# A change to a kernel

A Trainium2 kernel in raw Bass. Each change is traced through the code before it is run; then its result is given, and at the end why.

## The inputs

From the reference program:

~~~python
D_MODEL = 2048
BATCH = 1
SEQ = 256
DEPTH = 2
DEC_BATCH = 8
DEC_SEQ = 1
PAST_LEN = 2048
PAGE_SIZE = 128
N_A_LAYERS = DEPTH // 2
N_B_LAYERS = DEPTH - N_A_LAYERS
RMS_EPS = 1e-6
D_POOL = D_MODEL
POOL_WINDOWS = (2, 4, 8, 16)
N_POOL_GROUPS = len(POOL_WINDOWS)
POOL_GROUP_DIM = D_POOL // N_POOL_GROUPS
POOL_STATE = max(POOL_WINDOWS) - 1
HEAD_DIM = 128
DIL_PATTERNS = ((128, 1), (512, 4), (2048, 16))
N_DIL_GROUPS = len(DIL_PATTERNS)
HEADS_PER_GROUP = D_MODEL // 256
N_KV_HEADS = HEADS_PER_GROUP // 2
KV_DIM = N_KV_HEADS * HEAD_DIM
DIL_BLOCK = 128
MAX_WINDOW = max(w for w, _ in DIL_PATTERNS)
N_MEM = 256
MEM_HEADS = 4
MEM_HEAD_DIM = 128
MEM_DIM = MEM_HEADS * MEM_HEAD_DIM
D_FF = -(-8 * D_MODEL // (3 * 256)) * 256
kernel_name = 'yoco_pool_dilated_mem_decoder_step'
~~~

The reference program's inputs, by name, type and shape:

~~~text
x_prompt: float32 [1, 256, 2048]
x_sample: float32 [8, 1, 2048]
mem_prompt: float32 [1, 256, 2048]
state_pool: float32 [1, 8, 15, 2048]
cache_win_k: float32 [8, 2048, 4, 128]
cache_win_v: float32 [8, 2048, 4, 128]
cache_mem_k: float32 [2, 8, 256, 4, 128]
cache_mem_v: float32 [2, 8, 256, 4, 128]
norm_mix: float32 [2, 2048]
norm_mem_q: float32 [2, 2048]
norm_mem_kv: float32 [2, 2048]
norm_ffn: float32 [2, 2048]
pool_w_in: float32 [1, 2048, 2048]
pool_w_group: float32 [1, 4, 512, 512]
pool_scale: float32 [1, 2048]
pool_w_out: float32 [1, 2048, 2048]
norm_kv: float32 [2048]
w_k_shared: float32 [2048, 512]
w_v_shared: float32 [2048, 512]
dil_w_q: float32 [1, 2048, 3072]
dil_w_o: float32 [1, 1024, 2048]
mem_w_q: float32 [2, 2048, 512]
mem_w_k: float32 [2, 2048, 512]
mem_w_v: float32 [2, 2048, 512]
mem_w_o: float32 [2, 512, 2048]
ffn_w_gate: float32 [2, 2048, 5632]
ffn_w_up: float32 [2, 2048, 5632]
ffn_w_down: float32 [2, 5632, 2048]
norm_final: float32 [2048]
~~~

## The kernel

This version passes the check below. Parts that the changes do not touch are left out, as marked.

~~~python
from contextlib import ExitStack
import numpy as np
import concourse.bass as bass
from concourse import mybir
F32 = mybir.dt.float32
F32R = mybir.dt.float32r
ALU = mybir.AluOpType
ACT = mybir.ActivationFunctionType
AX = mybir.AxisListType
P = 128
D = 2048
DC = D // P
TP = 256
TS = 8
T = TP + TS
# ... lines 16 to 20 left out
NG = 3
# ... lines 22 to 25 left out
NST = 15
# ... lines 27 to 29 left out
BLK = 2048
NSPLIT = 4
PARTS = (16, 16, 12)
GAIN = {"memkv": (0, 16), "mix": (32, 48), "memq": (64, 80), "ffn": (96, 112), "kv": (128,), "final": (144,),
# ... lines 34 to 46 left out
N0, G0 = {}, {}
# ... lines 48 to 59 left out
for _l in range(2):
    CACHED += [((f"mk{_l}", i), s) for i, s in enumerate((9, 10, 5, 9))]
    CACHED += [((f"mv{_l}", i), s) for i, s in enumerate((0, 1, 2, 3))]
# ... lines 63 to 72 left out
KT0 = {"m0": 0, "m1": TS}
STORED = [64, 64, 128, 128, 192, 192]
GAINS_IN = 16 * 7
XHI = {"memkv0": 0, "mix0": 1}
XS0 = {"memq0": 0, "ffn0": 16, "kv": 32, "mix1": 48, "memq1": 64, "ffn1": 80}
# ... lines 78 to 84 stand in the diff
    with ctx:
        def sb(name, shape, dt=F32):
            return ctx.enter_context(nc.sbuf_tensor(name, shape, dt))
        def sem(name):
            return ctx.enter_context(nc.semaphore(name))
# ... lines 90 to 94 left out
        raw = sb("raw", [P, NSPLIT, BLK])
        kx = sb("kx", [P, 2 * BLK])
        x = sb("x", [P, DC, T])
        with nc.sbuf_tensor("xs", [P, DC, 2, T], F32R) as xs:
            pass
        xs_flat = sb("xs_flat", [P, DC * 2 * T])
        with nc.sbuf_tensor("hA", [P, 8, 2, T], F32R) as hA:
# ... lines 102 to 105 left out
        att = sb("att", [P, 16 * T])
# ... lines 107 to 112 left out
        ident = sb("ident", [P, P])
        ones = sb("ones", [P, P])
        gains = sb("gains", [P, 176])
        R = sb("R", [P, T])
        Rc = sb("Rc", [P, 3])
        ssq = sb("ssq", [P, 2, T])
        eps = sb("eps", [P, 1])
        small = sb("small", [P, 32])
        ssqc = sb("ssqc", [P, 6])
        memT = kx[:, :].rearrange("p (m t) -> p m t", m=DC)
        tmp = sb("tmp", [P, 2360])
        qd = att[:, 0:12 * T].rearrange("p (a g h t) -> p a g h t", a=2, g=NG, h=2)
        qm = att[:, 0:4 * T].rearrange("p (h t) -> p h t", h=NH_MEM)
        NJ = P + 1
        def sample_keys():
            return kx[:, 0:TS * NG * NJ].rearrange("p (g b j) -> p g b j", g=NG, b=TS)
        def sample_values_at(kv, g, b):
            if kv == KVH - 1:
                home, at = xs_flat, 1152 + g * 1024
            elif g == 0:
                home, at = (kx, TS * NG * NJ) if b < TS - 1 else (tmp, 2064 - (TS - 1) * P)
            else:
                home, at = ((mKT[:, 0].rearrange("p h t -> p (h t)"), mV[:, 0].rearrange("p c k -> p (c k)"))[g - 1], 0)
            return home, at + b * P
        rows_in, rows_turned = kx[:, 0:NG * MEMD], kx[:, NG * MEMD:2 * NG * MEMD]
        k_turned = nc.dram_tensor("k_turned", (NG * MEMD, TS * P), F32, kind="Internal").ap()
        def KTm(b):
            home, at = ((kx, 0), (att, 4 * T), (kx, BLK), (hA_flat, 8 * T))[b // 2]
            return home[:, at + (b % 2) * 1024:at + (b % 2 + 1) * 1024].rearrange("p (h j) -> p h j", h=NH_MEM)
        QzD = att[:, 3168:3552].rearrange("p (k g b c) -> p k g b c", k=KVH, g=NG, b=TS)
        QzM = att[:, 3936:4064].rearrange("p (b h c) -> p b h c", b=TS, h=NH_MEM)
# ... lines 144 to 146 left out
        UP = TP + 16
        U, Ta, Tb = (tmp[:, i * 2 * UP:(i + 1) * 2 * UP].rearrange("p (m t) -> p m t", m=2) for i in range(3))
        wsum = tmp[:, 6 * UP:6 * UP + 128].rearrange("p (m b) -> p m b", m=DC)
        ut = kv_flat[:, 1024:1536].rearrange("p (m t) -> p m t", m=DC)
        ut_rows = kv_flat[:, 1536:2048]
# ... lines 152 to 157 stand in the diff
        zF = xs_flat[:, 0:16 * T].rearrange("p (j m t) -> p j m t", j=8, m=2)
        gain_rows = att[:, 2048:2304]
        VT = att[:, 2048:2048 + 4 * T].rearrange("p (h t) -> p h t", h=KVH)
        S = tmp[:, 0:1152]
        def scores_of(h):
# ... lines 163 to 167 left out
        PsDf = att[:, 3552:3552 + NG * NJ]
        PsD = PsDf.rearrange("p (g j) -> p g j", g=NG)
        PTzD = att[:, 3940:4036].rearrange("p (g b c) -> p g b c", g=NG, b=TS)
        OsD = att[:, 4036:4164]
# ... lines 172 to 174 left out
        stdc = sb("stdc", [P, 3])
        sq = sb("sq", [P, 2, T])
        Vsm = sq[0:TS, :, :].rearrange("p m t -> p (m t)")[:, 0:MEMD]
        sq_flat = sq[:, :, :].rearrange("p m t -> p (m t)")
        Vrep = sq_flat[:, 0:MEMD]
        scales = tmp[:, 2064:2320].rearrange("p (i q) -> p i q", i=2)
        PsM = sq[:, :, 0:TP]
        acc = ctx.enter_context(nc.psum_tensor("acc", [P, 4, 512], F32))
        ab = ctx.enter_context(nc.psum_tensor("ab", [P, 4, 512], F32))
# ... lines 184 to 187 left out
        turned = sem("turned")
# ... lines 189 to 193 left out
        stat_ready, std_ready = sem("stat_ready"), sem("std_ready")
# ... lines 195 to 197 left out
        sq_ready, sq_added = sem("sq_ready"), sem("sq_added")
# ... lines 199 to 206 left out
        kt_ready, kt_free = sem("kt_ready"), sem("kt_free")
        qz_ready = sem("qz_ready")
        v_used = sem("v_used")
        cached_in = [sem(f"cached_in{i}") for i in range(15)]
# ... lines 211 to 216 stand in the diff
        stored = [sem("stored0"), sem("stored1")]
        out_done = sem("out_done")
        side_turned, side_free = sem("side_turned"), sem("side_free")
        vs_done = sem("vs_done")
# ... lines 221 to 272 left out
        def raw_as(slot, nk):
            return raw[:, slot, :].rearrange("p (k c) -> p k c", k=nk)
        def cached(key, j=0):
# ... lines 276 to 286 left out
            if key[0][0] == "m":
                home, at = {5: (hA_flat, 8 * T), 9: (kv_flat, 0), 10: (kx, BLK)}.get(s, (xs_flat, s * BLK))
                return home[:, at:at + BLK]
            raise KeyError(key)
        def load_cached(eng, key):
# ... lines 292 to 295 left out
            elif key == ("x", 0):
                eng.dma_start(cached(key), a["x_prompt"][0, 0:P, :]).then_inc(done, 16)
            elif key == ("x", 1):
                eng.dma_start(cached(key), a["x_prompt"][0, P:2 * P, :]).then_inc(done, 16)
            elif kind == "x":
                eng.dma_start(cached(key), a["x_sample"][:, 0, :].rearrange("b (h c) -> (b h) c", h=2)).then_inc(done, 16)
            elif kind == "state":
                rows = a["state_pool"][0].rearrange("b t c -> (b t) c")
                for j in range(2):
                    eng.dma_start(cached(key, j)[0:TS * NST, :], rows[:, 1024 * j:1024 * (j + 1)]).then_inc(done, 16)
            elif kind[0] == "m":
# ... lines 307 to 311 left out
        def landed(eng, n, half, more=0):
            eng.wait_ge(raw_in[n % NSPLIT][half], more * 4 + 16 * (n // NSPLIT + 1))
        def half_block(buf, n, half):
            return buf[:, n % NSPLIT, half * BLK // 2:(half + 1) * BLK // 2]
        def by_columns(n):
            name = [p for p, nb, _ in PHASES if nb and N0[p] <= n][-1]
            return name in ("grp", "mo0", "mo1", "f0d2", "f1d2", "doa", "dob")
# ... lines 319 to 326 stand in the diff
            return rows, dst[:, 1024 * j:1024 * (j + 1)], src, Rc[0:rows, c:c + 1]
        block = ctx.enter_context(nc.Block())
        @block.sync
        def _(eng):
            def load_block(n):
# ... lines 332 to 355 left out
            def cols(w, k0, nk, c):
# ... lines 357 to 366 left out
            while n < NBLOCKS:
                name = [p for p, nb, _ in PHASES if nb and N0[p] <= n][-1]
                if name in in_loop and n == N0[name]:
# ... lines 370 to 372 left out
                    if name[2] == "g":
                        loop_blocks(name, turns, per, lambda i, j: cols(
                            a["ffn_w_gate" if j < 2 else "ffn_w_up"][l], 8 * (j % 2), 8, i * 256 + f0 * P))
                    else:
                        loop_blocks(name, turns, per, lambda i, j: cols(
# ... lines 378 to 381 left out
                n += 1
                if n == NSPLIT:
                    load_cached(eng, ("x", 0))
                if n == NSPLIT + 2:
                    load_cached(eng, ("x", 2))
# ... lines 387 to 399 stand in the diff
            following = counter()
            def hi_half(n, half, more=0):
                landed(eng, n, half, more)
                nc.scalar.activation(half_block(whi, n, half), half_block(raw, n, half), ACT.Copy).then_inc(hi_ready, 1)
            def hi(n, more=0):
                for half in range(2):
                    hi_half(n, half, more)
            def upto(n):
                while at[0] <= min(n, NBLOCKS - 1):
                    hi(at[0])
                    at[0] += 1
            def root(k, width=T, cols=0):
                eng.wait_ge(stat_ready, k)
                if width:
                    last = nc.scalar.activation(std[:, 0:width], ab[:, 3, 0:width], ACT.Sqrt, bias=eps[:, :], scale=1.0 / D)
# ... lines 415 to 421 stand in the diff
                following(eng, nb_ready)
                for out, in_, b, d in parts:
                    last = nc.scalar.activation(out, in_, ACT.Exp, bias=small[:, b:b + 1], scale=SCALE,
                                                accum_out=small[:, d:d + 1])
                last.then_inc(e_ready, 1)
            def side_copy(k, out):
                eng.wait_ge(side_turned, k + 1)
                rows, width = out.shape
                nc.scalar.copy(out, ab[0:rows, 0:2, :].rearrange("p b c -> p (b c)")[:, 0:width]).then_inc(side_free, 1)
# ... lines 431 to 435 left out
            def squares(gen, j, g):
                q = SQ0[gen]
                eng.wait_ge(acc_free, g + 1)
                if j > 1 or j and q:
                    eng.wait_ge(sq_added, 8 * q + j - 1)
                nc.scalar.activation((sq if j else ssq)[:, :, :], x[:, 2 * j:2 * j + 2, :], ACT.Square).then_inc(sq_ready, 1)
# ... lines 442 to 456 left out
            def memory_keys_turned(l, b):
                eng.wait_ge(kt_ready, KT0[f"m{l}"] + b + 1)
                src = ab[:, 0:2, :] if b < 4 else acc[:, 2 * (G0[f"mq{l}"] % 2):2 * (G0[f"mq{l}"] % 2) + 2, :]
# ... lines 460 to 469 left out
            def mem_attention(l):
# ... lines 471 to 476 left out
                def samples_exp(q):
                    softmax_exp([(PsM[:, q, :], acc[:, sc + q, 0:TP], 16 + q, 20 + q)])
# ... lines 479 to 532 left out
            eng.dma_start(ident[:, :], a["c_ident"]).then_inc(ident_in, 16)
# ... lines 534 to 538 left out
            eng.wait_ge(turned, TURN0["memload0"] + 2)
# ... lines 540 to 566 left out
            nc.scalar.activation(stdc[:, 0:2], ssqc[:, 0:2], ACT.Sqrt, bias=eps[:, :], scale=1.0 / D).then_inc(std_ready, 1)
# ... lines 568 to 588 left out
            for gi in range(4):
                upto(N0["grp"] + gi + 2)
                for j in range(2):
# ... lines 592 to 594 left out
                    for m in range(2):
                        c = GAIN["scale"][0] + 4 * gi + 2 * j + m
                        last = nc.scalar.activation(zF[:, 2 * gi + j, m, :], acc[:, 2 * (g % 2) + m, 0:T], ACT.Copy, scale=gains[:, c:c + 1])
# ... lines 598 to 613 left out
            for m in range(0, DC, 2):
# ... lines 615 to 621 left out
            def dil_exp(h):
                c = 2 * (h == NH - 1)
                softmax_exp([(part, part, c + i, 4 + c + i) for i, part in enumerate(scores_of(h))])
# ... lines 625 to 634 left out
            def last_scales(h):
                eng.wait_ge(inverse_ready, h - 5)
                for i in range(2):
                    d = 12 + 2 * (h == NH - 1) + i
                    last = nc.scalar.activation(scales[:, i, :], ident[:, :], ACT.Copy, scale=small[:, d:d + 1])
# ... lines 640 to 666 left out
            high_items("ffn1", 1)
            ffn(1)
            for j in range(8):
                upto(N0["f1d2"] + 3 * (j // 2) + 4)
                squares("final", j, G0["f1d2"] + j)
# ... lines 672 to 678 stand in the diff
                rows, dst, src, r = output_item(k)
                nc.scalar.activation(dst, src, ACT.Copy, scale=r).then_inc(y_out[1], 1)
        @block.tensor
        def _(eng):
            mm = nc.tensor.matmul
# ... lines 684 to 689 left out
            def products(out, s, col, tile, first, last):
                hi_, lo_ = tile
                w_hi, w_lo = whi[:, s, col:col + P], wlo[:, s, col:col + P]
                mm(out, w_hi, hi_, start=first, stop=False)
                mm(out, w_hi, lo_, start=False, stop=False)
                return mm(out, w_lo, hi_, start=False, stop=last)
# ... lines 696 to 704 left out
            def pair_item(n, g, nb, tile, ready=None, nmore=0, gmore=0, width=T, after_first=None, halves=None):
                item_free(g, gmore)
                for i in range(nb):
                    for k in range(8):
                        if k % 4 == 0:
                            block_ready(n + i, k // 4, nmore)
                        if ready is not None:
                            ready(8 * i + k)
                        for m in range(2):
                            last = products(acc[:, 2 * (g % 2) + m, 0:width], (n + i) % NSPLIT, k * 256 + m * P,
# ... lines 715 to 721 left out
            def pair_phase(name, items, nb, tile, ready=None, width=T, after_first=None):
                for j in range(items):
                    pair_item(N0[name] + nb * j, G0[name] + j, nb, tile, ready if j == 0 else None, width=width,
                              after_first=after_first if j == 0 else None)
            def pair_loop(name, turns, items, tile, ready=None):
                with eng.Fori(0, turns) as i:
                    for j in range(items):
                        pair_item(N0[name] + 2 * j, G0[name] + j, 2, tile, ready if j == 0 else None,
                                  nmore=2 * items * i, gmore=items * i)
            def quad_item(n, g, nb, tile, ready, after_first=None):
                for i in range(nb):
                    block_ready(n + i, 1)
                    for m in range(4):
                        if i == 0 and m % 2 == 0:
                            item_free(g + m // 2)
                        for k in range(4):
                            if m == 0 and ready is not None:
                                ready(4 * i + k)
                            last = products(acc[:, 2 * ((g + m // 2) % 2) + m % 2, 0:T], (n + i) % NSPLIT,
# ... lines 741 to 743 left out
            def value_phase(name, tile, ready, after=None, after_block=0):
                n, g = N0[name], G0[name]
                item_free(g)
                for i in range(4):
                    s = (n + i) % NSPLIT
                    for k in range(4):
                        if k % 2 == 0:
                            eng.wait_ge(hi_ready, 2 * (n + i) + k // 2 + 1)
                        if ready is not None:
                            ready(4 * i + k)
                        w_hi = whi[:, s, k * 512:(k + 1) * 512]
                        for c in range(2):
                            x_hi, x_lo = (part[:, c * P:(c + 1) * P] for part in (tile or xtile)(4 * i + k))
                            mm(acc[:, 2 * (g % 2) + c, :], x_hi, w_hi, start=i == k == 0, stop=False)
                            mm(acc[:, 2 * (g % 2) + c, :], x_lo, w_hi, start=False, stop=False)
                    for k in range(4):
# ... lines 760 to 762 left out
                        for c in range(2):
                            x_hi = (tile or xtile)(4 * i + k)[0][:, c * P:(c + 1) * P]
                            last = mm(acc[:, 2 * (g % 2) + c, :], x_hi, w_lo, start=False, stop=i == 3 and k == 3)
# ... lines 766 to 769 left out
            def side_turn(k, parts):
                if k:
                    eng.wait_ge(side_free, k)
                for rows, j, n, src in parts:
                    last = nc.tensor.transpose(ab[0:rows, j // 4, (j % 4) * P:(j % 4) * P + n],
                                               src, ident[0:src.shape[0], 0:src.shape[0]])
                last.then_inc(side_turned, 1)
            def turn_item(g, parts):
                item_free(g)
                for rows, j, n, src in parts:
                    last = nc.tensor.transpose(acc[0:rows, 2 * (g % 2) + j // 4, (j % 4) * P:(j % 4) * P + n],
                                               src, ident[0:src.shape[0], 0:src.shape[0]])
                last.then_inc(turned, 1)
            def row_statistics(k, d, samples):
                eng.wait_ge(diag_ready, d)
                for c in range(2):
                    last = mm(ab[:, 3, c * P:(c + 1) * P], ones[:, :], sq_flat[:, c * P:(c + 1) * P], start=True, stop=True)
                if samples:
                    last = mm(ab[:, 3, TP:T], ones[:, :], ssq[:, 0, 0:TS], start=True, stop=True)
                last.then_inc(stat_ready, 1)
            def statistics(gen):
                q = SQ0[gen]
# ... lines 792 to 803 stand in the diff
                sc, vo = 2 * (g % 2), 2 * ((g + 1) % 2)
                def scores(h):
                    eng.wait_ge(acc_free, g + h // 2 + 1)
                    if h == 0:
                        eng.wait_ge(kt_free, k0 + 4)
                    if h >= 2:
                        eng.wait_ge(e_ready, E0[f"m{l}"] + h - 1)
                    for q in range(2):
                        last = mm(ab[:, h % 2, q * TP:(q + 1) * TP], qm[:, h, q * P:(q + 1) * P], mKT[:, l, h, :],
                                  start=True, stop=True)
                    last.then_inc(s_ready, 1)
                def turn_probabilities(h):
                    following(eng, p_ready)
                    for k in range(2):
                        for q in range(2):
                            last = nc.tensor.transpose(ab[:, 2, k * TP + q * P:k * TP + (q + 1) * P],
                                                       Pm[:, h % 2, q, k * P:(k + 1) * P], ident[:, :])
                    last.then_inc(t_ready, 1)
                def weigh(h):
# ... lines 823 to 825 left out
                    out = acc[:, vo + 1, 0:TP] if h % 2 else ab[:, 3, 0:TP]
                    for k in range(2):
                        last = mm(out, mV[:, l, k, h * P:(h + 1) * P], PTm[:, k, :], start=k == 0, stop=k == 1)
                    last.then_inc(o_ready, 1)
                def turn_keys(b):
# ... lines 831 to 834 left out
                    elif b:
                        eng.wait_ge(kt_free, k0 + b)
                    rows = cached(key).rearrange("p (b k c) -> p b k c", b=2, k=2)
                    for h in range(NH_MEM):
                        for k in range(2):
                            j = 2 * h + k
                            dst = (ab[:, j // 4] if b < 4 else acc[:, sc + j // 4])[:, (j % 4) * P:(j % 4 + 1) * P]
                            last = nc.tensor.transpose(dst, rows[:, b % 2, k, h * P:(h + 1) * P], ident[:, :])
                    last.then_inc(kt_ready, 1)
                def sample_scores(q):
                    eng.wait_ge(qz_ready, l + 1)
                    eng.wait_ge(kt_free, k0 + TS)
                    for h in range(NH_MEM):
                        for b in range(4 * q, 4 * q + 4):
                            r = 32 * (b % 4)
                            last = mm(acc[r:r + NH_MEM, sc + q, 0:TP], QzM[:, b, h, :], KTm(b)[:, h, :],
# ... lines 851 to 853 left out
                def turn_samples(q):
                    following(eng, p_ready)
                    for k in range(2):
                        last = nc.tensor.transpose(ab[:, q, k * P:(k + 1) * P], PsM[:, q, k * P:(k + 1) * P], ident[:, :])
                    last.then_inc(t_ready, 1)
                def sample_values(q, between=None):
# ... lines 860 to 862 left out
                    for k in range(2):
                        for h in range(NH_MEM):
                            for b in range(4 * q, 4 * q + 4):
                                rows = cached((f"mv{l}", b // 2)).rearrange("p (b k c) -> p b k c", b=2, k=2)
                                r = 32 * (b % 4)
                                last = mm(acc[r:r + NH_MEM, vo + q, 0:P], PTzM[:, k, b, h, :],
                                          rows[:, b % 2, k, h * P:(h + 1) * P], start=k == h == 0, stop=k == 1 and h == NH_MEM - 1)
# ... lines 870 to 873 left out
                def turn_outputs(q):
                    following(eng, os_ready)
                    nc.tensor.transpose(ab[:, q, TP:TP + P], Os[:, q, :], ident[:, :]).then_inc(t_ready, 1)
# ... lines 877 to 927 left out
            def dil_out(h):
# ... lines 929 to 931 left out
                mm(ab[:, head_bank(h), P:TP], V[:, 1, v], PT[:, TP:TP + P], start=False, stop=True).then_inc(o_ready, 1)
# ... lines 933 to 950 left out
            def dil_sample_values(kv):
                following(eng, pt_ready)
                eng.wait_ge(*((values_landed, 64 * (kv + 1)) if kv < KVH - 1 else (last_values, 48)))
                for g in range(NG):
                    for q in range(2):
                        for i in range(4):
                            b = 4 * q + i
                            home, at = sample_values_at(kv, g, b)
# ... lines 959 to 961 left out
            def dil_turn_outputs(kv):
                following(eng, os_ready)
                nc.tensor.transpose(ab[:, sample_bank(kv), P:2 * P], OsD, ident[:, :]).then_inc(t_ready, 1)
# ... lines 965 to 975 left out
            def last_head_out(h):
# ... lines 977 to 979 left out
                mm(ab[:, head_bank(h), P:TP], V[:, 1, v], PT[:, TP:TP + P], start=False, stop=True).then_inc(last_out, 1)
# ... lines 981 to 988 left out
            def second_products(i, k0, k1):
# ... lines 990 to 993 left out
                for m in range(2 * (i % 2), 2 * (i % 2) + 2):
                    for k in range(k0, k1):
                        last = products(acc[:, 2 * (g % 2) + m % 2, 0:T], n % NSPLIT, k * 512 + m * P, htile(4 + k), k == 0, k == 3)
# ... lines 997 to 1026 left out
            for i in range(12):
                mm(acc[:, 3, 0:P], ones[:, :], ones[:, :], start=True, stop=True)
# ... lines 1029 to 1033 left out
            def keep_busy(n):
                for _ in range(n):
                    mm(ab[:, 3, 0:P], ones[:, :], ones[:, :], start=True, stop=True)
# ... lines 1037 to 1040 left out
            nc.tensor.transpose(ab[:, 0, 0:P], gain_rows[:, 0:P], ident[:, :])
            nc.tensor.transpose(ab[:, 0, P:P + 48], gain_rows[0:48, P:2 * P], ident[0:48, 0:48]).then_inc(gains_turned, 1)
            cached_landed(eng, ("mem", 1))
            item_free(G0["memload1"])
            for m in range(8):
                last = nc.tensor.transpose(acc[:, m // 4, (m % 4) * P:(m % 4 + 1) * P],
                                           cached(("mem", 1))[:, m * P:(m + 1) * P], ident[:, :])
                if m % 4 == 3:
                    last.then_inc((first_turned, turned)[m // 4], 1)
# ... lines 1050 to 1078 left out
            def turn_output(k):
                c, j = divmod(k, 2)
                g = G0["y"] + k
                eng.wait_ge(y_ready, 4 * j + 4)
                if k < 2:
# ... lines 1084 to 1096 stand in the diff
                    g_, d_ = f"f{l}g{part}", f"f{l}d{part}"
                    turns = PARTS[part] // 2
                    if part == 0:
                        pair_item(N0[g_], G0[g_], 2, xtile, xs_wait(f"ffn{l}"), after_first=lambda: statistics(f"ffn{l}"))
                        pair_item(N0[g_] + 2, G0[g_] + 1, 2, xtile)
# ... lines 1102 to 1109 left out
                    else:
                        for q in range(4):
                            if l == 1 and q == 3:
                                turn_output(2)
# ... lines 1114 to 1122 left out
            def turn_shared(k, of, g):
                eng.wait_ge(acc_free, g + 2)
                side_turn(SIDE[k], [(P, 4 * c + h, P, of[:, h, c * P:(c + 1) * P]) for c in range(2) for h in range(KVH)])
            def turn_shared_samples(k, of):
                side_turn(SIDE[k] + 1, [(TS, h, P, of[:, h, TP:T]) for h in range(KVH)])
# ... lines 1128 to 1145 left out
            dil_last()
            pair_phase("doc", 4, 1, htile)
            mem_layer(1)
            eng.wait_ge(y_ready, 4)
            turn_output(0)
# ... lines 1151 to 1159 stand in the diff
            at = [0]
            following = counter()
            def lo(n, more=0):
                for half in range(2):
                    eng.wait_ge(hi_ready, more * 2 + (2 * n + half + 1))
                    v.tensor_tensor(half_block(wlo, n, half), half_block(raw, n, half), half_block(whi, n, half).bitcast(F32),
                                    ALU.subtract).then_inc(lo_ready, 1)
            def upto(n):
                while at[0] <= min(n, NBLOCKS - 1):
                    lo(at[0])
                    at[0] += 1
            def block_used(n, more=0, half=2):
                eng.wait_ge(half_used, more * 2 + (2 * n + half))
            def banks(g, width=T):
                return acc[:, 2 * (g % 2):2 * (g % 2) + 2, 0:width]
            def columns(g):
                return acc[:, 2 * (g % 2):2 * (g % 2) + 2, :].rearrange("p b (s c) -> p (b s) c", c=P)
            def twice(ap):
                return ap.rearrange("p (o t) -> p o t", o=1).to_broadcast([P, 2, ap.shape[1]])
            def rms(k, width=T, cols=0, signal=None):
                eng.wait_ge(std_ready, k + 1)
                if width:
                    v.reciprocal(R[:, 0:width], std[:, 0:width])
# ... lines 1183 to 1189 stand in the diff
            def split_x(gain, m0, width=T):
                def dst(m, part):
                    return xs[:, m, part, 0:width]
                for m in (m0, m0 + 1):
                    v.tensor_scalar(dst(m, 0), x[:, m, 0:width], gains[:, gain + m:gain + m + 1], None, ALU.mult)
                eng.drain()
                for m in (m0, m0 + 1):
                    v.scalar_tensor_tensor(out=dst(m, 1), in0=x[:, m, 0:width], scalar=gains[:, gain + m:gain + m + 1],
                                           in1=dst(m, 0).bitcast(F32), op0=ALU.mult, op1=ALU.subtract).then_inc(xs_ready, 1)
# ... lines 1199 to 1204 left out
            def add_x(g, m0):
                dst = x[:, m0:m0 + 2, :]
                v.tensor_tensor(dst, banks(g), dst, ALU.add).then_inc(acc_free, 1)
            def final_tiles(m0):
                eng.drain()
                for m in (m0, m0 + 1):
                    c = GAIN["final"][0] + m
                    last = v.tensor_scalar(xg[:, m, :], x[:, m, :], gains[:, c:c + 1], None, ALU.mult)
                last.then_inc(y_ready, 1)
            def split_h(h, t, src, tn=2):
# ... lines 1215 to 1219 left out
            v.memset(ones[:, :], 1.0).then_inc(ones_ready, 1)
            v.memset(eps[:, :], EPS)
            v.memset(ab[:, :, :], 0.0).then_inc(zeros_ready, 1)
            def memory_turned(g, c, j):
                eng.wait_ge(turned, g + 1)
# ... lines 1225 to 1228 left out
            v.tensor_copy(memT[:, 0:4, P:2 * P], acc[:, 0, :].rearrange("p (s c) -> p s c", c=P)).then_inc(first_copied, 1)
            eng.wait_ge(turned, G0["memload1"] + 1)
            v.tensor_copy(memT[:, 4:8, P:2 * P], acc[:, 1, :].rearrange("p (s c) -> p s c", c=P)).then_inc(acc_free, 1)
# ... lines 1232 to 1242 left out
            def diagonals(c0):
# ... lines 1244 to 1249 left out
                for c in range(2):
                    last = v.tensor_scalar(sq_flat[:, c * P:(c + 1) * P], ident[:, :], ssqc[:, c0 + c:c0 + c + 1], None, ALU.mult)
# ... lines 1252 to 1256 left out
            def memory_values(l):
                g = G0[f"memv{l}"]
                block_used(N0[f"memv{l}"] + 3)
                for c in range(2):
                    last = v.tensor_scalar(mV[:, l, c, :], acc[:, 2 * (g % 2) + c, :], Rc[:, c:c + 1], None, ALU.mult)
# ... lines 1262 to 1273 left out
            def state_turned(j):
                eng.wait_ge(side_turned, SIDE["st"] + j + 1)
                for q in range(2):
                    w = 2 << (2 * j + q)
                    rows = side_columns[:, 4 * q:4 * q + 4, 0:TS * NST].rearrange("p s (b t) -> p s b t", t=NST)
# ... lines 1279 to 1307 left out
            eng.wait_ge(stat_ready, STAT["mem"])
# ... lines 1309 to 1312 left out
            v.tensor_reduce(ssq[:, 0, 0:TS], squares.rearrange("p m b -> p b m"), AX.X, ALU.add).then_inc(diag_ready, 1)
# ... lines 1314 to 1337 left out
            for j in range(8):
# ... lines 1339 to 1356 left out
                for i in range(gi + 1):
                    dst, first = (Ta, Tb)[i % 2], 2 * step - 1
# ... lines 1359 to 1405 left out
            def samples_out(bank, heads, q):
                src = bank.rearrange("p (m r) -> p r m", r=32)[:, 0:heads, :]
                dst = [hA[:, 0:heads, part, TP + 4 * q:TP + 4 * q + 4] for part in range(2)]
# ... lines 1409 to 1411 left out
            def mem_attention(l):
# ... lines 1413 to 1439 left out
                def samples_turned(q):
                    following(eng, t_ready)
                    cols = ab[:, q, 0:2 * P].rearrange("p (k m r) -> p k m r", k=2, r=32)
                    dst = PTzM.rearrange("p k b h c -> p k b (h c)")
# ... lines 1444 to 1446 left out
                def samples_rows(q):
                    eng.wait_ge(v_used, VU0[f"m{l}"] + 4 * q + 4)
                    v.tensor_copy(Os[:, q, :], acc[:, 2 * ((g + 1) % 2) + q, 0:P]).then_inc(os_ready, 1)
# ... lines 1450 to 1504 left out
            def ffn(l, gen):
                for part in range(3):
# ... lines 1507 to 1538 left out
                    if part < 2:
                        nd, gd = N0[f"f{l}d{part}"], G0[f"f{l}d{part}"]
                        with eng.Fori(0, 4) as i:
                            for j in range(2):
# ... lines 1543 to 1545 left out
                                dst = x[:, bass.ds(4 * i + 2 * j, 2), :]
                                v.tensor_tensor(dst, banks(gd + j), dst, ALU.add).then_inc(acc_free, 1)
# ... lines 1548 to 1635 left out
            def dil_samples_turned(bank=3):
                following(eng, t_ready)
                cols = ab[:, bank, 0:NG * P].rearrange("p (g i r) -> p g i r", g=NG, r=32)
# ... lines 1639 to 1647 left out
            def dil_samples_out(kv, bank=3):
                following(eng, t_ready)
                src = ab[:, bank, P:2 * P].rearrange("p (i q h) -> p q h i", q=16, h=2)[:, 0:2]
                dst = [hA[:, 2 * kv:2 * kv + 2, part, TP:T].rearrange("p h (q i) -> p q h i", q=2) for part in range(2)]
                v.tensor_copy(dst[0], src)
                eng.drain()
                v.tensor_tensor(dst[1], src, dst[0].bitcast(F32), ALU.subtract).then_inc(h_ready, 1)
# ... lines 1655 to 1679 left out
            for hp in range(4):
                for j in range(6):
                    n, g = N0["dq"] + 6 * hp + j, G0["dq"] + 3 * hp + j // 2
                    upto(n + 2)
                    if j % 2:
                        block_used(n)
                        dst = qd[:, hp % 2, j // 2]
                        v.tensor_tensor(dst, banks(g), twice(R[:, :]), ALU.mult).then_inc(acc_free, 1)
                        eng.drain()
                        for q in range(2):
                            v.tensor_copy(QzD[:, hp, j // 2, 4 * q:4 * q + 4, 2 * q:2 * q + 2],
                                          dst[:, :, TP + 4 * q:TP + 4 * q + 4].rearrange("p h b -> p b h"))
                    if j == 5:
                        v.tensor_copy(sample_keys()[:, :, :, P],
                                      KT[:, hp, TP:T].rearrange("p (o b) -> p o b", o=1).to_broadcast([P, NG, TS]))
# ... lines 1695 to 1699 left out
            def last_inverses(h):
                d = 12 + 2 * (h == NH - 1)
                following(eng, e_ready)
                v.reciprocal(small[:, d:d + 2], small[:, d - 8:d - 6]).then_inc(inverse_ready, 1)
# ... lines 1704 to 1738 left out
                if j in (1, 3):
                    upto(N0["doc"] + j // 2 + 1)
                if j > 3:
                    upto(N0["doc"] + min(j - 1, 5))
# ... lines 1743 to 1750 stand in the diff
        @block.gpsimd
        def _(eng):
            gp = nc.gpsimd
            def add_squares(gen):
                q = SQ0[gen]
                for j in range(1, 7 if gen == "final" else 8):
                    eng.wait_ge(sq_ready, 8 * q + j + 1)
                    gp.tensor_tensor(ssq[:, :, :], ssq[:, :, :], sq[:, :, :], ALU.add).then_inc(sq_added, 1)
                    eng.drain()
                if gen != "final":
                    gp.tensor_tensor(ssq[:, 0, :], ssq[:, 0, :], ssq[:, 1, :], ALU.add).then_inc(sq_added, 1)
# ... lines 1762 to 1780 left out
            def quadrant(rows, j, first=0, n=32):
                return rows[32 * j + first:32 * j + first + n, :]
            def store_keys(dst, rows, done):
                for j in range(4):
                    eng.dma_start(dst[:, :, 32 * j:32 * j + 32].rearrange("(b t) h d -> t h b d", t=32),
                                  quadrant(rows, j).rearrange("t (h b d) -> t h b d", h=4, d=32)).then_inc(done, 16)
            for j, name in enumerate(("norm_mem_kv", "norm_mix", "norm_mem_q", "norm_ffn")):
# ... lines 1788 to 1793 left out
            for j in range(4):
                src = [quadrant(ut_rows, j, r, n).rearrange("t (m d) -> t m d", d=32) for r, n in ((0, NST), (NST, TS))]
                dst = [rows.rearrange("t (m d) -> t m d", d=P)[:, :, 32 * j:32 * j + 32]
                       for rows in (pool_p[0, 0], pool_s[0, :, NST - 1, :])]
                for k in range(2):
                    eng.dma_start(dst[k], src[k]).then_inc(stored[j % 2], 16)
# ... lines 1800 to 1804 left out
            def natural_rows(of, g, cols, b):
                return of[b, PAST - WIN_KEYS * DILS[g]:PAST].rearrange("(p q) h d -> p q (h d)", q=DILS[g])[:, 0, cols]
            for b in range(TS):
# ... lines 1808 to 1812 left out
                for j in range(4):
                    dst = k_turned.rearrange("(x t) (b j s) -> t b j x s", t=32, j=4, s=32)[:, b, j]
                    eng.dma_start(dst, quadrant(rows_turned, j).rearrange("t (x s) -> t x s", s=32)).then_inc(keys_stored, 16)
# ... lines 1816 to 1819 left out
            def load_values(kv):
                for g, d in enumerate(DILS):
                    src = a["cache_win_v"][:, PAST - WIN_KEYS * d:PAST, kv, :].rearrange("b (p q) d -> p q b d", q=d)[:, 0]
                    for b0, b1 in ((0, TS - 1), (TS - 1, TS)) if g == 0 and kv < KVH - 1 else ((0, TS),):
                        home, at = sample_values_at(kv, g, b0)
                        eng.dma_start(home[:, at:at + (b1 - b0) * P].rearrange("p (b d) -> p b d", d=P),
# ... lines 1826 to 1891 left out
~~~

## The check

Each version is built for the chip and then run in the instruction-level simulator with its race detector on. The run must end, and the outputs must be finite and agree with the reference within bounds. A version can fail by a data race, a semaphore race, a deadlock, NaN or inf, wrong values, a read of memory that it has not written, or a refusal by the build. The simulator fills memory that was never written with NaN and refuses most reads of bytes that still belong to an earlier tile. The race detector takes semaphore waits and drains, with what follows from them, as order. Queue order serves between TensorE's matmuls and transposes, except in the row-tile case below; on another engine it does not order a compute instruction's write after an earlier compute instruction's read, whatever the distance. It also counts as data races, when nothing orders them, two engines on one PSUM bank and 32-partition quadrant, reads included; two matmuls from different row tiles of one tiling mode into one bank and quadrant; and two Pool instructions in which different Q7 cores both read or both write the same 16 partitions, the cores being counted from each operand's start partition. A wait on an engine's compute instruction covers its earlier compute instructions. Most reads of SBUF or PSUM bytes last written under another tensor's name are refused, padding included.

## Change 1, to the kernel above

~~~diff
--- before.py
+++ after.py
@@ -78,7 +78,7 @@
 SIDE = {"xs": 0, "xt": 1, "st": 5, "vt": 7}
 SQ0 = {"memq0": 0, "ffn0": 1, "kv": 2, "memq1": 3, "ffn1": 4, "final": 5}
 STAT = {"mem": 1, "mix0": 2, "memq0": 3, "ffn0": 4, "kv": 5, "memq1": 6, "ffn1": 7, "final": 8}
-OUT_TURN = (2, 3, 1, 4, 5, 6)
+OUT_TURN = (2, 3, 1, 4, 5)
 def trunk(nc, a, o):
     (y_p, y_s, pool_p, pool_s, wk_p, wv_p, k_s, v_s, mem_k_p, mem_v_p) = o
     ctx = ExitStack()
@@ -152,6 +152,8 @@
         usm = tmp[:, 2200:2216].rearrange("p (m b) -> p m b", m=2)
         us2 = tmp[:, 2216:2232].rearrange("p (m b) -> p m b", m=2)
         invc = tmp[:, 2232:2296].rearrange("p (g t) -> p g t", g=4)
+        samples_32 = att[:, 512:512 + DC * TS]
+        squares_packed = att[:, 640:640 + 4 * 4 * TS]
         stage = att[:, 0:1024]
         stage2 = att[:, 1024:2048]
         stage_u = kv_flat[:, 0:1024]
@@ -211,6 +213,7 @@
         rows_landed, keys_blocked, keys_stored = sem("rows_landed"), sem("keys_blocked"), sem("keys_stored")
         keys_landed, values_landed, last_values = sem("keys_landed"), sem("values_landed"), sem("last_values")
         y_ready = sem("y_ready")
+        samples_packed = sem("samples_packed")
         y_out = [sem("y_out0"), sem("y_out1")]
         rms_ready = sem("rms_ready")
         y_stored = sem("y_stored")
@@ -319,8 +322,10 @@
         xg = xs_flat[:, 0:DC * T].rearrange("p (m t) -> p m t", m=DC)
         def output_item(k):
             c, j = divmod(k, 2)
-            rows, dst = (P, raw[:, c, :]) if c < 2 else (TS, att[0:TS, 0:D])
             g = G0["y"] + k
+            if c == 2:
+                return 4 * TS, att[0:4 * TS, 0:512], acc[0:4 * TS, 2 * (g % 2), 0:512], Rc[0:4 * TS, 2:3]
+            rows, dst = P, raw[:, c, :]
             banks = ab if c == 1 else acc
             at = 2 * j if c == 1 else 2 * (g % 2)
             src = banks[0:rows, at:at + 2, :].rearrange("p b c -> p (b c)")
@@ -387,13 +392,15 @@
                     load_cached(eng, ("x", 1))
                 if n == NSPLIT + 3:
                     load_cached(eng, ("state", 0))
-            for c in range(3):
-                dst, src = (y_p[0, c * P:(c + 1) * P, :], raw[:, c, :]) if c < 2 else (y_s[:, 0, :], att[0:TS, 0:D])
+            for c in range(2):
+                if c == 1:
+                    eng.wait_ge(y_out[0], 3)
+                    eng.dma_start(y_s.rearrange("b o (m c) -> (b o m) c", m=4), att[0:4 * TS, 0:512]).then_inc(y_stored, 16)
                 for k in range(2):
                     eng.wait_ge(y_out[k], c + 1)
                     cols = slice(k * 1024, (k + 1) * 1024)
-                    eng.dma_start(dst[:, cols], src[:, cols]).then_inc(y_stored, 16)
-            eng.wait_ge(y_stored, 16 * 6)
+                    eng.dma_start(y_p[0, c * P:(c + 1) * P, cols], raw[:, c, cols]).then_inc(y_stored, 16)
+            eng.wait_ge(y_stored, 16 * 5)
         @block.scalar
         def _(eng):
             at = [0]
@@ -415,7 +422,7 @@
                 if cols:
                     last = nc.scalar.activation(stdc[:, 0:2], ab[:, 3, 300:302], ACT.Sqrt, bias=eps[:, :], scale=1.0 / D)
                 if cols == 3:
-                    last = nc.scalar.activation(stdc[0:TS, 2:3], ab[0:TS, 3, 302:303], ACT.Sqrt, bias=eps[0:TS, :],
+                    last = nc.scalar.activation(stdc[0:4 * TS, 2:3], ab[0:4 * TS, 3, 302:303], ACT.Sqrt, bias=eps[0:4 * TS, :],
                                                 scale=1.0 / D)
                 last.then_inc(std_ready, 1)
             def softmax_exp(parts):
@@ -672,7 +679,7 @@
             upto(NBLOCKS - 1)
             nc.scalar.preload_act_table(ACT.Sqrt)
             root(STAT["final"], 0, 3)
-            for k in range(1, 6, 2):
+            for k in (1, 3):
                 eng.wait_ge(turned, TURN0["y"] + OUT_TURN[k])
                 if k == 1:
                     eng.wait_ge(rms_ready, 1)
@@ -792,12 +799,16 @@
                 eng.wait_ge(sq_added, 8 * (q + 1))
                 mm(ab[:, 3, 0:T], ones[:, :], ssq[:, 0, :], start=True, stop=True).then_inc(stat_ready, 1)
             def final_statistics(of, first):
-                for c in range(3):
-                    tn = P if c < 2 else TS
+                for c in range(2):
                     for m in range(2):
-                        last = mm(ab[0:tn, 3, 300 + c:301 + c], of[:, m, c * P:c * P + tn], ones[:, 0:1],
+                        last = mm(ab[:, 3, 300 + c:301 + c], of[:, m, c * P:(c + 1) * P], ones[:, 0:1],
                                   start=first and c == m == 0, stop=not first and m == 1, skip_group_check=True)
-                return last
+            def final_sample_statistics():
+                eng.wait_ge(samples_packed, 2)
+                for i in range(4):
+                    last = mm(ab[0:4 * TS, 3, 302:303], squares_packed[:, 4 * TS * i:4 * TS * (i + 1)], ones[:, 0:1],
+                              start=False, stop=i == 3, skip_group_check=True)
+                last.then_inc(stat_ready, 1)
             def mem_attention(l):
                 n, g = N0[f"mq{l}"], G0[f"mq{l}"]
                 h0, k0 = H0[f"m{l}"], KT0[f"m{l}"]
@@ -1084,13 +1095,17 @@
                     item_free(g)
                 elif k == 3:
                     eng.wait_ge(std_ready, STAT["final"] + 1)
-                elif k > 3:
-                    eng.wait_ge(y_out[k % 2], 1)
-                rows, t0 = (P, c * P) if c < 2 else (TS, TP)
                 at = 2 * j if c == 1 else 2 * (g % 2)
                 for m in range(8):
-                    last = nc.tensor.transpose((ab if c == 1 else acc)[0:rows, at + m // 4, (m % 4) * P:(m % 4 + 1) * P],
-                                               xg[:, 8 * j + m, t0:t0 + rows], ident[:, :])
+                    last = nc.tensor.transpose((ab if c == 1 else acc)[:, at + m // 4, (m % 4) * P:(m % 4 + 1) * P],
+                                               xg[:, 8 * j + m, c * P:(c + 1) * P], ident[:, :])
+                last.then_inc(turned, 1)
+            def turn_output_samples():
+                eng.wait_ge(samples_packed, 1)
+                eng.wait_ge(y_out[0], 1)
+                for m in range(4):
+                    last = nc.tensor.transpose(acc[0:4 * TS, 2 * ((G0["y"] + 4) % 2), m * P:(m + 1) * P],
+                                               samples_32[:, m * 4 * TS:(m + 1) * 4 * TS], ident[:, :])
                 last.then_inc(turned, 1)
             def ffn(l):
                 for part in range(3):
@@ -1151,9 +1166,11 @@
             eng.wait_ge(sq_added, 8 * SQ0["final"] + 6)
             final_statistics(ssq, True)
             eng.wait_ge(sq_ready, 8 * SQ0["final"] + 8)
-            final_statistics(sq, False).then_inc(stat_ready, 1)
-            for k in (1, 3, 4, 5):
-                turn_output(k)
+            final_statistics(sq, False)
+            final_sample_statistics()
+            turn_output(1)
+            turn_output(3)
+            turn_output_samples()
         @block.vector
         def _(eng):
             v = nc.vector
@@ -1183,7 +1200,7 @@
                 if cols:
                     v.reciprocal(Rc[:, 0:2], stdc[:, 0:2])
                 if cols == 3:
-                    last = v.reciprocal(Rc[0:TS, 2:3], stdc[0:TS, 2:3])
+                    last = v.reciprocal(Rc[0:4 * TS, 2:3], stdc[0:4 * TS, 2:3])
                     if signal is not None:
                         last.then_inc(signal, 1)
                 eng.drain()
@@ -1743,8 +1760,15 @@
             low_tiles("memq1", DC - 2)
             mem_layer(1)
             ffn(1, None)
+            v.tensor_copy(samples_32.rearrange("p (g b m) -> p m g b", g=4, b=TS),
+                          xg[:, :, TP:T].rearrange("p (m g) b -> p m g b", g=4)).then_inc(samples_packed, 1)
+            for i, (of, ready, count) in enumerate(((ssq, sq_added, 8 * SQ0["final"] + 6), (sq, sq_ready, 8 * SQ0["final"] + 8))):
+                eng.wait_ge(ready, count)
+                out = squares_packed[:, 8 * TS * i:8 * TS * (i + 1)].rearrange("p (m b o) -> p m b o", m=2, b=TS)
+                last = v.tensor_copy(out, of[:, :, TP:T].rearrange("p m (b o) -> p m b o", o=1).to_broadcast([P, 2, TS, 4]))
+            last.then_inc(samples_packed, 1)
             rms(STAT["final"], 0, 3, rms_ready)
-            for k in range(0, 6, 2):
+            for k in (0, 2, 4):
                 eng.wait_ge(turned, TURN0["y"] + OUT_TURN[k])
                 rows, dst, src, r = output_item(k)
                 v.tensor_scalar(dst, src, r, None, ALU.mult).then_inc(y_out[0], 1)
~~~

### Trace

1. The hunks, in order.
- `OUT_TURN` loses its sixth entry.
- `samples_32` = `att[:, 512:640]` and `squares_packed` = `att[:, 640:768]` are new views.
- Semaphore `samples_packed` is new.
- `output_item(4)` becomes 32 rows by 512 columns, from one `acc` bank to `att[0:32, 0:512]`, with `Rc[0:32, 2:3]`.
- Sync stores `y_s` as one DMA inside `c == 1`; the `y_stored` total becomes 80.
- ScalarE's sample root covers 32 partitions, and its output loop is `(1, 3)`.
- TensorE: `final_statistics` keeps two columns, `final_sample_statistics` makes the third, and `turn_output_samples` replaces items 4 and 5.
- VectorE: the reciprocal is 32 rows; one copy fills `samples_32`, two fill `squares_packed`.

2. Does the new sample layout land in the right output rows? `samples_32.rearrange("p (g b m) -> p m g b", g=4, b=TS)` puts item (m, g, b) at column 32g + 4b + m, and its source is chunk 4m + g of `xg`. Block g = 0 takes columns 0 to 31, so row 4b + m gets chunk 4m at columns 0 to 127. Block g = 3 gives chunk 4m + 3 at columns 384 to 511. Row 4b + m therefore holds features 512m to 512m + 511. The destination `"b o (m c) -> (b o m) c"` with m = 4 names the same row 4b + m. The layout is right; each side of the copy has three free dims.

3. Do the sums of squares match those rows? For i = 0 (`ssq`), columns 0 to 63 of `squares_packed` hold (m, b, o), each sample repeated four times; for i = 1 (`sq`), columns 64 to 127. The four matmuls take 32 columns each: `ssq` m = 0, 1, then `sq` m = 0, 1. Output row 4b + o gets the whole sum of sample b, so `Rc[0:32, 2:3]` agrees with step 2.

4. Does column 302 start clean with `start=False`? The `c == m == 0` matmul of `final_statistics(ssq, True)` writes all 128 partitions of `ab` bank 3 with start set. The Trainium skill's PSUM page states that such a matmul clears the bits of the whole 2 KiB bank on the quadrants written, and that a later matmul without it overwrites where the bit is clear. The first sample matmul overwrites and the next three add. Only the last of them raises `stat_ready`, so ScalarE reads bank 3 after all the sums.

5. Turn counts: `turned` rises for items 2, 0, 1, 3 and then the samples, values 1, 2, 3, 4, 5. `OUT_TURN` = (2, 3, 1, 4, 5) names those values by k, so k = 4 waits for 5. The samples go to `acc` bank `2 * ((G0["y"] + 4) % 2)`, the first bank of item 0's pair. `eng.wait_ge(y_out[0], 1)` is VectorE's completed read of item 0; item 1 lies in the other pair and items 2 and 3 in `ab`. Four transposes of 128 columns fill exactly one bank. No bank conflict shows.

6. Stores: VectorE raises `y_out[0]` to 1, 2, 3 for k = 0, 2, 4. Sync waits for 3 before the `y_s` DMA. With c = 0 there are two DMAs, with c = 1 three: 5 × 16 = 80, matching the last wait.

7. Can the new waits close a cycle? VectorE waits for `sq_added` 46 and `sq_ready` 48. GpSimd's final loop, j = 1 to 6, reaches 46. ScalarE's j = 7 square reaches 48 after `sq_added` 46 and `acc_free` from the additions in `ffn(1, None)`. Neither depends on `samples_packed`. TensorE waits for `samples_packed` at 2 and later at 1; both increments come from VectorE, in queue order. No cycle appears.

8. Is `att[:, 512:768]` free? Its last named use in these lines is `qm`, columns 0 to 1055, read by TensorE in the memory attention of layer 1. VectorE has since waited on results of the whole FFN, which TensorE issues later. The output area `att[0:32, 0:512]` does not meet either new view. No stale reader shows in the printed lines.

9. Who orders the reads of the new copies? For `squares_packed`, `ssq` comes from GpSimd and `sq` from ScalarE; the two `eng.wait_ge(ready, count)` close both. For `samples_32`, the source is `xg[:, :, TP:T]`, all 16 chunks, written by VectorE's own `final_tiles`.

10. `final_tiles(m0)` begins with `eng.drain()`, then issues `v.tensor_scalar(xg[:, m, :], ...)` for two chunks and ends with `last.then_inc(y_ready, 1)`. Turning j = 1 needs `y_ready` 8, so eight calls happen, the last for chunks 14 and 15. The drain of one call covers the preceding call's writes: chunks 0 to 13 are ordered when the eighth call starts. Chunks 14 and 15 have no later drain in `final_tiles`.

11. Does something between them and the copy give order? After `ffn(1, None)` the next line is `v.tensor_copy(samples_32...)`, with neither a wait nor a drain. The old code ran `rms(...)` there and VectorE read no `xg` afterwards; TensorE read it behind `y_ready`. The new copy does not wait on `y_ready`. A roundabout order through TensorE would need its wait for `y_ready` 8, in `turn_output(1)`, which is issued after `final_sample_statistics` and so comes too late. The kernel drains at such places elsewhere, as in `dil_samples_out`. The end of VectorE's `ffn` is left out; a drain there would close this, but none is printed.

12. The same question for `Rc`: the 32-row reciprocal is followed by `eng.drain()` in `rms` before item 4 reads it. That closes.

13. Layout, statistics, banks, counts and stores hold. The exposed place is the copy that reads chunks 14 and 15 of `xg` right behind the `tensor_scalar` instructions that write them, on VectorE, with no printed drain or wait. The forecast is a data race there, tempered by the unprinted tail of `ffn`.

Verdict before the run: it fails with a data race (chance of passing: 30 in 100).

### Result

The version failed with a data race.

~~~text
RaceCondition: Single-core race (core 0)
READ(xs_flat) without proper synchronization with prior op WRITE(xs_flat) which is DVE instruction #1711, but this READ is only synchronized with DVE instructions through #1710.
Prior Instruction I-16286 : DVE TensorScalarPtr out=[dt.float32@xs_flat_set+3696:[[8448, 128], [1, 264]]] in=[dt.float32@x_set+3696:[[4224, 128], [1, 264]], dt.float32@gains_set+158:[[176, 128], [1, 1]]] op0=AluOpType.mult reverse0=False op1=AluOpType.bypass reverse1=False apply_transpose=False is_tensor_scalar_addr=False is_scalar_tensor_tensor=False is_tensor_tensor_scan=False negate_second_output=False 
Current Instruction I-16288 : DVE TensorCopy out=[dt.float32@att_set+512:[[4224, 128], [1, 4], [4, 32]]] in=[dt.float32@xs_flat_set+256:[[8448, 128], [264, 16], [1, 8]]]  update:S[samples_packed]++1
~~~

## Trying a fix

Steps 10, 11 and 13 found this fault: write #1711 at `xs_flat` offset 3696 = 14 × 264 is chunk 14, and the `samples_32` copy is ordered only through #1710. VectorE must drain before that copy, which covers chunk 15 too.

~~~diff
--- before.py
+++ after.py
@@ -1761,4 +1761,5 @@
             mem_layer(1)
             ffn(1, None)
+            eng.drain()
             v.tensor_copy(samples_32.rearrange("p (g b m) -> p m g b", g=4, b=TS),
                           xg[:, :, TP:T].rearrange("p (m g) b -> p m g b", g=4)).then_inc(samples_packed, 1)
~~~

The drain completes both last `tensor_scalar` writes of `xg` before the copy reads all 16 chunks. It changes no semaphore count, memory area or wait, so it cannot close a cycle. The other two copies read `ssq` and `sq` behind their own waits. What remains is a fault that the first one hid, in the `att` area, in the third statistics column or in the sample store; the traced counts and layouts speak against one. Chance of passing: 86 in 100.

The patched version passed the check.

The run confirms that the added `eng.drain()` closes the race and that no second fault shows in the check; the patched version was not run on a chip. The patch cures the fault and keeps the whole change. A drain at the end of `final_tiles` would also serve, but would run in every call.

## Why change 1 failed

The check does not take VectorE's queue order as order between a write and a later read; a drain or a semaphore wait has to stand between them. The Trainium skill's VectorE page agrees: the pipeline flush does not make a same-engine read after write safe.

Before the change, TensorE read `xg`, behind `eng.wait_ge(y_ready, 4 * j + 4)`.

That page also measured that one intervening op removes the stale read, which fits chunk 14. Chunk 15 has no intervening op, and the copy reads its last 8 columns. Harm on a chip is therefore unclear; not run.

The trace in hindsight. The forecast was right. Step 10 found the pair of chunks and step 11 decided it; both hold. The recounts hold too: `y_ready` 8, `sq_added` 46, `sq_ready` 48, `turned` 1 to 5, stores 5 × 16 = 80.

Step 11 left the unprinted tail of VectorE's `ffn` open; the result settles that it holds no covering drain or wait. Step 8 partly rested on left-out lines for the last use of `att`; the patched version keeps that layout and passes in the simulator. The trace named no second fault.

To carry over. When a change adds a VectorE read of a tile that VectorE itself wrote, look for a drain or a semaphore wait after the last write. A drain at the start of the writing helper covers only the calls before it.
